# A change to a kernel

A Trainium2 kernel in Tile. Each change is traced through the code before it is run; then its result is given, and at the end why.

## The inputs

From the reference program:

~~~python
D_MODEL = 1024
BATCH = 1
SEQ = 1024
DEPTH = 2
DEC_BATCH = 8
DEC_SEQ = 8
PAST_LEN = 8192
PAGE_SIZE = 128
N_MIXERS = 2
N_CONV_LAYERS = (DEPTH + 1) // 2
N_SSM_LAYERS = DEPTH // 2
CONV_WIDTH = 31
GROUP_SIZE = 16
N_GROUPS = D_MODEL // GROUP_SIZE
STATE_DIM = 64
D_FF = int(math.ceil(8 * D_MODEL / 3 / 256)) * 256
EPS = 1e-6
DT_MIN = 1e-3
DT_MAX = 1e-1
kernel_name = "hybrid_conformer_conv_s5_decoder_step"
~~~

The reference program's inputs, by name, type and shape:

~~~text
x_prompt: float32 [1, 1024, 1024]
x_sample: float32 [8, 8, 1024]
cache_conv: float32 [1, 8, 30, 1024]
state_ssm_re: float32 [1, 8, 64, 64]
state_ssm_im: float32 [1, 8, 64, 64]
norm_mix: float32 [2, 1024]
norm_ffn: float32 [2, 1024]
norm_final: float32 [1024]
conv_w_pw1: float32 [1, 1024, 2048]
conv_b_pw1: float32 [1, 2048]
conv_w_dw: float32 [1, 31, 1024]
conv_b_dw: float32 [1, 1024]
conv_ln_g: float32 [1, 1024]
conv_ln_b: float32 [1, 1024]
conv_w_pw2: float32 [1, 1024, 1024]
ssm_lam_re: float32 [1, 64, 64]
ssm_lam_im: float32 [1, 64, 64]
ssm_log_dt: float32 [1, 64]
ssm_b_re: float32 [1, 64, 64, 16]
ssm_b_im: float32 [1, 64, 64, 16]
ssm_c_re: float32 [1, 64, 16, 64]
ssm_c_im: float32 [1, 64, 16, 64]
ssm_d: float32 [1, 1024]
ssm_w_glu: float32 [1, 1024, 2048]
ssm_b_glu: float32 [1, 2048]
ffn_w_gate: float32 [2, 1024, 2816]
ffn_w_up: float32 [2, 1024, 2816]
ffn_w_down: float32 [2, 2816, 1024]
~~~

## The kernel

This version passes the check below. Parts that the changes do not touch are left out, as marked.

~~~python
import math
from contextlib import ExitStack, contextmanager
import concourse.bass as bass
import concourse.tile as tile
from concourse import mybir
from concourse._compat import with_exitstack
F32 = mybir.dt.float32
F32R = mybir.dt.float32r
I32 = mybir.dt.int32
AF = mybir.ActivationFunctionType
ALU = mybir.AluOpType
P = 128
D = 1024
NFB = D // P
SEQ = 1024
NB, NS = 8, 8
L = 8
NCK = SEQ // L
NCOL = NB + NCK
NT = L * NCOL
DFF = 2816
NFF = DFF // P
# ... lines 23 to 25 left out
NM = 5
PADC = NM - 1
YLAG = 2
LAG = 2
G, C, PS = 64, 16, 64
# ... lines 31 to 37 stand in the diff
CH = ((0, 408), (408, 408), (816, 272))
HT, QT = NT // 2, NT // 4
NPR, NKP = NFF // 2, NFB // 2
K_GM0, K_GF0, K_GM1, K_GF1, K_GFIN = 0, 8, 16, 24, 32
K_B1V, K_B1G, K_BDW, K_LNG, K_LNB, K_BGV, K_BGG = 40, 48, 56, 64, 72, 80, 88
# ... lines 43 to 53 left out
def decoder_kernel(ctx: ExitStack, tc: tile.TileContext, A):
    nc = tc.nc
    V, S, PE, GP, SP = nc.vector, nc.scalar, nc.tensor, nc.gpsimd, nc.sync
    cpool = ctx.enter_context(tc.tile_pool(name="cpool", bufs=1))
    spool = ctx.enter_context(tc.tile_pool(name="spool", bufs=2))
    wpool = ctx.enter_context(tc.tile_pool(name="wpool", bufs=3))
# ... lines 60 to 62 left out
    dram = ctx.enter_context(tc.tile_pool(name="dram", bufs=1, space=bass.MemoryType.DRAM))
# ... lines 64 to 67 left out
    def big(name, dt=F32):
        return bpool.tile([P, NT], dt, tag="big", name=name)
    def claim(t):
        GP.memset(t[:, :1], 0.0)
    @contextmanager
    def later(n):
        at = tc.cur_priority
        tc.cur_priority = at + n
        yield
        tc.cur_priority = at
    def col(k, i=0):
        return cst[:, k + i : k + i + 1]
    def mm_bank(name):
        return psum.tile([P, 512], F32, tag="mm", name=name)
# ... lines 82 to 90 left out
        wh = wpool.tile([P, D], F32R, tag="wg", name=f"{name}h", bufs=6)
        S.activation(wh, w, AF.Copy)
        wl = wpool.tile([P, D], F32R, tag="wg", name=f"{name}l", bufs=6)
# ... lines 94 to 97 left out
    def product(ps, w, wcols, x, first, last, chunks=range(len(CH))):
        wh, wl = w[0][:, wcols], w[1][:, wcols]
        for i, (a, b) in enumerate(((wh, x[0]), (wh, x[1]), (wl, x[0]))):
            for c in chunks:
                o, n = CH[c]
                PE.matmul(ps[c][:, :n], a, b[:, o : o + n], start=first and i == 0, stop=last and i == 2)
    def kcols(k):
        return slice(k * P, (k + 1) * P)
    def split_scaled(x, gain, name):
        h = big(f"{name}h", F32R)
        S.activation(h, x, AF.Copy, scale=gain)
        lo = big(f"{name}l", F32R)
        V.scalar_tensor_tensor(lo, x, gain, h.bitcast(F32), op0=ALU.mult, op1=ALU.subtract)
# ... lines 111 to 117 left out
    def feature_sum(accs, o, n, scale, add, name):
        nb = n // TB
        ps = aux_bank(f"{name}ps")
# ... lines 121 to 129 left out
    def inv_sqrt(s, name, E=V, between=lambda: None):
# ... lines 131 to 133 left out
        for _ in range(3):
            E.tensor_mul(t, q, s)
            between()
            if E is V:
# ... lines 138 to 140 left out
            else:
                E.tensor_mul(t, t, q)
                E.tensor_scalar(t, t, -0.5, 1.5, op0=ALU.mult, op1=ALU.add)
                E.tensor_mul(q, q, t)
        return q
    def diagonal(q, o, n, name, place=big, E=V):
        dg = place(f"{name}dg")
        nb = n // TB
        E.tensor_mul(
            dg[:TB, :n].rearrange("p (c t) -> p c t", t=TB),
            ident[:TB, :TB].unsqueeze(1).to_broadcast([TB, nb, TB]),
# ... lines 152 to 159 stand in the diff
                PE.matmul(ps[:, :cn], ones[:TB], dg[:TB, co - o : co - o + cn], start=True, stop=True)
                S.activation(out[:, co - at : co - at + cn], ps[:, :cn], AF.Copy)
    def spread_steps(q, ps, o, n, name, E):
        dg = diagonal(q, o, n, name, E=E)
        for j in range(o // NCOL, (o + n) // NCOL):
            PE.matmul(
                ps[:, :NCOL],
                cst[:TB, K_RJ + L - j : K_RJ + L - j + P],
                dg[:TB, j * NCOL - o : (j + 1) * NCOL - o],
                start=o == HT and j == o // NCOL,
                stop=o == QT and j == (o + n) // NCOL - 1,
            )
    class SquareSum:
        def __init__(self, name, piece=big, pool=lambda fb, o: False):
            self.name, self.piece, self.pool, self.k = name, piece, pool, 0
            self.acc, self.begun = None, set()
        def add(self, x, fb, o=0, n=NT):
            c = slice(o, o + n)
            E = GP if self.pool(fb, o) else V
            if self.acc is None:
                self.acc = big(f"{self.name}acc")
            acc = self.acc[:, c]
            if o not in self.begun:
                self.begun.add(o)
                S.activation(acc, x[:, c], AF.Square)
            else:
# ... lines 186 to 192 stand in the diff
    xt = []
    SP.dma_start(cst, A["cst"])
    first_w = []
    for fb in range(NFB):
        t = big(f"x{fb}")
        SP.dma_start(t, A["xT"][fb * P : (fb + 1) * P])
        xt.append(t)
        if fb < 2:
            first_w.append(fetch_weight(A["pw1"][fb * NFB], f"p{'vg'[fb]}0"))
    xn = []
    for fb in range(NFB):
        xn.append(split_scaled(xt[fb], col(K_GM0, fb), f"c{fb}"))
        if fb < 2:
            first_w[fb] = split_weight(*first_w[fb])
    ss = SquareSum("r0")
    for fb in range(NFB):
        ss.add(xt[fb], fb)
    q = ss.inv(0, NT)
# ... lines 211 to 215 left out
    def ssm_parameters():
# ... lines 217 to 222 left out
        def small(keep=False, w=1):
# ... lines 224 to 226 left out
            place = next(p for p in scratch if p[1] + w <= NT // G)
# ... lines 228 to 257 left out
        V.tensor_scalar(q, q, magic, None, op0=ALU.subtract)
# ... lines 259 to 272 left out
        V.tensor_scalar(fh, fh, 768.0, None, op0=ALU.subtract)
# ... lines 274 to 282 left out
        V.tensor_scalar(tq, tr, magic, None, op0=ALU.add)
        V.tensor_scalar(tq, tq, magic, None, op0=ALU.subtract)
# ... lines 285 to 288 left out
        V.tensor_scalar(tq, tr, magic, None, op0=ALU.add)
        V.tensor_scalar(tq, tq, magic, None, op0=ALU.subtract)
# ... lines 291 to 297 left out
        den, inv, t1 = small(), small(), small()
# ... lines 299 to 307 left out
        V.tensor_scalar(zsf, zsf, col(K_SIG), None, op0=ALU.mult)
# ... lines 309 to 312 left out
        V.tensor_scalar(nr, ar, 1.0, None, op0=ALU.subtract)
# ... lines 314 to 325 left out
        V.tensor_scalar(t1, cfi, col(K_KI), None, op0=ALU.mult)
        V.scalar_tensor_tensor(kcr, cfr, col(K_KR), t1, op0=ALU.mult, op1=ALU.add)
        V.tensor_scalar(t1, cfr, col(K_KI), None, op0=ALU.mult)
        V.scalar_tensor_tensor(kci, cfi, col(K_KR), t1, op0=ALU.mult, op1=ALU.subtract)
# ... lines 330 to 353 left out
        ssm.update(Ar=Ar, Ai=Ai, m8=m8, zc=zc, zs=zs, kcr=kcr, kci=kci, p8=p8, q8=q8, e=e, et=et, ed=ed)
        for nm in ("v1", "w1", "tt", "tc", "ts"):
            ssm[nm] = [dram.tile([P, D], F32, name=f"st_{nm}{fb}") for fb in range(NFB)]
    def transpose_powers():
        e, et = ssm["e"], ssm["et"]
        for b in range(2):
            ps = aux_bank(f"et{b}")
# ... lines 361 to 372 left out
    def ssm_tables(pool, u):
        fb, half = u // 2, u % 2
# ... lines 375 to 403 left out
            bc = pool.tile([P, 5, GU, C], F32, tag="bc", name=f"bc{u}", bufs=1)
            xb = pool.tile([P, 3, GU, C], F32, tag="xb", name=f"xb{u}", bufs=1)
# ... lines 406 to 429 left out
        ps = aux_bank(f"kr{u}")
# ... lines 431 to 440 left out
        tt = buf()
        tv = tt[:, :512].rearrange("p (gc i) -> p gc i", i=L)
        V.tensor_scalar(tv, kv, col(K_MJ, 0), None, op0=ALU.mult)
# ... lines 444 to 448 left out
    def rotations(fb):
        gs = slice(fb * GF, (fb + 1) * GF)
        tcos, tsin, t1 = [big(f"rot{fb}_{i}") for i in range(3)]
        cv, sv, tmp = [t[:, :D].rearrange("p (g n) -> p g n", n=NCK) for t in (tcos, tsin, t1)]
        GP.tensor_copy(cv[:, :, 0], ssm["zc"][:, 0, gs])
        GP.tensor_copy(sv[:, :, 0], ssm["zs"][:, 0, gs])
        for lv in range(NLV):
            k = 1 << lv
            shp = [P, GF, k]
            ck = ssm["zc"][:, lv, gs].unsqueeze(2).to_broadcast(shp)
            sk = ssm["zs"][:, lv, gs].unsqueeze(2).to_broadcast(shp)
            c0, s0 = cv[:, :, :k], sv[:, :, :k]
            c1, s1 = cv[:, :, k : 2 * k], sv[:, :, k : 2 * k]
            ta = tmp[:, :, :k]
            GP.tensor_mul(c1, c0, ck)
            GP.tensor_mul(ta, s0, sk)
            GP.tensor_sub(c1, c1, ta)
            GP.tensor_mul(s1, s0, ck)
            GP.tensor_mul(ta, c0, sk)
            GP.tensor_add(s1, s1, ta)
        SP.dma_start(ssm["tc"][fb], tcos[:, :D])
        SP.dma_start(ssm["ts"][fb], tsin[:, :D])
    ASUM = {
# ... lines 472 to 479 left out
    BSUM = {
        1: ("11", "22", 1),
        2: ("11",),
        3: ("12", "22", -1),
        4: ("21", "11", -1),
        5: ("22",),
# ... lines 486 to 499 stand in the diff
                bo = bh * HT + s * QT
                mm = PE.matmul(
                    ps[s - at][:, :QT],
                    a[:, ah * an + ac : ah * an + ac + P],
                    b[:, bo : bo + QT],
                    start=first and i == 0,
                    stop=last and i == 2,
                )
        return mm
# ... lines 509 to 516 stand in the diff
            self.k += 1
            return self.pool.tile([P, HT], F32, tag="tmp", name=f"{self.name}t{self.k}", bufs=2)
        def feed(self, fb):
# ... lines 520 to 539 stand in the diff
                    self.combine(i, p)
        def before(self, i):
            if i == 4:
                self.some(4)
# ... lines 544 to 624 stand in the diff
            4: (("21", 1), ("11", 1)),
            2: (("21", 1), ("22", -1)),
            6: (("22", 1),),
            1: (("11", 1), ("22", 1)),
            3: (("12", 1), ("22", 1)),
# ... lines 630 to 634 left out
        def raw(side, w, p, i):
            pp = p // 2
            key = (side, w, pp, i if side == "b" and w in ("12", "21") else 0)
            n = 512 if side == "a" else HT
            if key not in kept:
                t = kept[key] = big(f"{name}{side}{w}_{pp}_{i}")
                m = min(2, NPR - 2 * pp)
# ... lines 642 to 652 left out
        def operands(i, p):
            last = i == order[-1]
# ... lines 655 to 657 left out
                ga = wpool.tile([P, D], F32R, tag="wg", name=f"{name}da{i}_{p}", bufs=6)
# ... lines 659 to 662 left out
            nm = f"{name}d{i}_{p}"
            operand(
                ga, 512, ASUM[i], lambda w: raw("a", w, p, i), GP,
                lambda: tp.tile([P, 512], F32, tag="ws", name=f"{nm}s", bufs=2),
            )
            operand(
                gb, HT, BSUM[i], lambda w: raw("b", w, p, i), GP if last and p % 2 else V,
                lambda: tp.tile([P, HT], F32, tag="bs", name=f"{nm}t", bufs=2),
# ... lines 671 to 679 left out
        def piece(nm):
            return tp.tile([P, HT], F32, tag="bs", name=nm, bufs=2)
        ss = SquareSum(f"{name}n", piece, lambda fb, o: o >= HT or fb % 2)
        def done(j, w, o=None, n=HT):
            fb = 2 * j + int(w[0]) - 1
            o = (int(w[1]) - 1) * HT if o is None else o
            if on_block is not None:
                on_block(fb, o, n)
            return fb, o
        xr, early, begun = [], [], {}
        for i in order[:-1]:
            ps = []
            for j in range(NJ):
                bank = mm_bank if j < 3 else aux_bank
                ps.append([bank(f"{name}d{i}_{j}_{s}") for s in range(2)])
            groups = [(0, 1)] + [(p,) for p in range(2, NPR - 2)] + [(NPR - 2, NPR - 1)]
            for g in groups:
                ops = begun.pop(i) if i in begun else [operands(i, p) for p in g]
# ... lines 698 to 704 stand in the diff
                        ss.add(xr[2 * j + 1], 2 * j + 1, HT, HT)
            if not xr:
                for fb in range(NFB):
                    xr.append(big(f"{name}xr{fb}"))
                    SP.dma_start(xr[fb], xd[layer][fb])
                xt[:] = xr
            k = order[order.index(i) + 1]
            if k != order[-1]:
                begun[k] = [operands(k, p) for p in groups[0]]
            for j in range(NJ):
                for s in range(2):
                    collect(i, j, ps[j][s], s)
                if i == 4:
                    done(j, "21")
                if i == 3:
                    done(j, "22")
# ... lines 721 to 726 left out
        if before_last is not None:
            before_last()
        i = order[-1]
        ops = early
        gens = []
        def follow(k, mm):
            with tc.issue_after(mm.ins):
                next(gens[k], None)
        def begin(o, mm):
            gens.append(on_chunk(ss, o, QT))
            follow(-1, mm)
        def outputs(k):
            for _ in gens[k]:
                pass
        bank = [mm_bank(f"{name}d{i}_{j}_0") for j in range(NJ)]
        for p in range(NPR):
            if p >= len(ops):
# ... lines 744 to 753 stand in the diff
            ss.piece = lambda nm: squares[s][:, j * QT : (j + 1) * QT]
            fb, o = done(j, "11", s * QT, QT)
            ss.add(xr[fb], fb, o, QT)
        for j in range(NJ):
            end(j, 0)
        bank = [mm_bank(f"{name}d{i}_{j}_1") for j in range(NJ)]
# ... lines 760 to 773 stand in the diff
        outputs(3)
    yt = []
    with tc.tile_pool(name="conv", bufs=2) as cv:
        def pointwise(fb):
            if fb == 0:
                wv, wg = first_w
            else:
                wv = load_weight(A["pw1"][fb], f"pv{fb}")
                wg = load_weight(A["pw1"][NFB + fb], f"pg{fb}")
            pv, pg = banks(f"pv{fb}"), banks(f"pg{fb}")
            if fb == 0:
                for k in range(NFB):
                    product(pv, wv, kcols(k), xn[k], k == 0, k == NFB - 1)
                    product(pg, wg, kcols(k), xn[k], k == 0, k == NFB - 1)
            else:
                for p, w in ((pv, wv), (pg, wg)):
# ... lines 790 to 808 left out
        def relayout(fb, v):
            f0 = slice(fb * P, (fb + 1) * P)
# ... lines 811 to 834 left out
        def depthwise(fb, uv, wr, y):
# ... lines 836 to 838 left out
            for h in range(2):
                ps = aux_bank(f"dw{fb}_{h}")
# ... lines 841 to 851 left out
                evac = S.activation(yu[:, h * 512 : (h + 1) * 512], ps, AF.Copy)
# ... lines 853 to 889 left out
        for fb in range(NFB + LAG):
# ... lines 891 to 901 left out
            if fb >= LAG:
                k = fb - LAG
                evac = depthwise(k, *staged[k])
# ... lines 905 to 908 left out
    with tc.tile_pool(name="lnp", bufs=2) as lp:
        def chunk_tile(tag, name, bufs=2):
# ... lines 911 to 921 left out
        def sums(o, n):
            nb = n // TB
            ps = aux_bank(f"ln{o}")
            for i, x in enumerate((ln["s"], ln["q"])):
                for k in range(nb):
                    at = i * nb + k
                    b = o + k * TB
                    mm = PE.matmul(ps[:TB, at : at + 1], x[:, b : b + TB], ones[:, 0:1], start=True, stop=True)
                    if o > 0 or i + k > 0:
                        tc.keep_in_program_order(mm)
            var, sm = [lp.tile([TB, nb], F32, tag="ls", name=f"ls{o}_{i}", bufs=6) for i in range(2)]
            V.tensor_scalar(sm, ps[:TB, :nb], 1.0 / D, None, op0=ALU.mult)
            V.tensor_scalar(var, ps[:TB, nb : 2 * nb], 1.0 / D, EPS, op0=ALU.mult, op1=ALU.add)
            return var, sm
        def scales(o, n, var, sm, between):
# ... lines 937 to 939 left out
            between()
            q = inv_sqrt(var, f"lv{o}", between=between)
            V.tensor_mul(sm, sm, q)
            out = []
            for nm, t in (("r", q), ("m", sm)):
# ... lines 945 to 950 stand in the diff
            def low(fb):
                h, lo = yn[fb]
                V.tensor_sub(lo[:, c], yt[fb][:, c], h[:, c].bitcast(F32))
            last = [None, None]
            for fb in range(NFB):
                y = yt[fb][:, c]
                if fb > 1:
                    with tc.issue_after(last[fb % 2].ins):
# ... lines 959 to 961 left out
                last[fb % 2] = V.tensor_sub(y, y, lm[:, :n])
                S.activation(y, y, AF.Silu, bias=col(K_LNB, fb), scale=col(K_LNG, fb))
                S.activation(yn[fb][0][:, c], y, AF.Copy)
# ... lines 965 to 975 left out
        for _ in work:
            pass
    xt = []
    with ExitStack() as st:
        mix, tp, tab = [st.enter_context(tc.tile_pool(name=nm, bufs=2)) for nm in ("mix0", "up0", "tab")]
        ahead = 3
        p2w = [load_weight(A["pw2"][fb], f"pw2_{fb}") for fb in range(ahead)]
        p2p = [[None] * len(CH) for _ in range(ahead)]
        for ci in range(len(CH)):
            for fb in range(ahead):
                p2p[fb][ci] = mm_bank(f"p2_{fb}_{ci}")
            for k in range(NFB):
                for fb in range(ahead):
                    product(p2p[fb], p2w[fb], kcols(k), yn[k], k == 0, k == NFB - 1, (ci,))
            if ci == 0:
                for fb in range(NFB):
                    xt.append(big(f"xr{fb}"))
                    SP.dma_start(xt[fb], A["xT"][fb * P : (fb + 1) * P])
            for fb in range(ahead):
                o, n = CH[ci]
# ... lines 996 to 1002 stand in the diff
            t = xt[fb]
            w = load_weight(A["pw2"][fb], f"pw2_{fb}")
            ps = banks(f"p2_{fb}")
            for k in range(NFB):
                product(ps, w, kcols(k), yn[k], k == 0, k == NFB - 1)
# ... lines 1008 to 1031 stand in the diff
            stash[fb][nm] = t
    hs = [dram.tile([P, L, NCOL], F32, name=f"hs{fb}") for fb in range(NFB)]
    rsu = cpool.tile([P, NCOL], F32, name="rsu")
    step_ps = []
    def store_x(fb, o, n):
        js = slice(o // NCOL, (o + n) // NCOL)
        SP.dma_start(hs[fb][:, js], xt[fb][:, o : o + n].rearrange("p (j n) -> p j n", n=NCOL))
    def step_scales(ss, o, n):
        E = V if o == QT else GP
        q = ss.inv(o, n, E)
        V.tensor_copy(prev[:, o // TB : (o + n) // TB], q)
        yield
        if not step_ps:
# ... lines 1045 to 1054 stand in the diff
        s0 = sm.tile([P, G, NB], F32, tag="s0", name="s0", bufs=1)
# ... lines 1056 to 1063 stand in the diff
                V.tensor_copy(rsu, step_ps[0][:, :NCOL])
            else:
                GP.tensor_mul(su[fb], su[fb], rsu.unsqueeze(1).to_broadcast([P, GF, NCOL]))
            st = stash[fb]
            v1 = st["v1"][:, :D].rearrange("p (g h q) -> p g h q", h=2, q=PS)
            v1s = big(f"v1s{fb}")
            v1x = v1s[:, :D].rearrange("p (g h q) -> p g h q", h=2, q=PS)
            w1 = st["w1"]
            w1s = big(f"w1s{fb}")
            for i in range(2):
                S.activation(v1x[:, :, i], v1[:, :, 1 - i], AF.Copy)
                S.activation(w1s[i * PS : (i + 1) * PS, :D], w1[(1 - i) * PS : (2 - i) * PS, :D], AF.Copy)
            st.update(v1v=v1, v1x=v1x, w1s=w1s)
        halves = {}
        def state_inputs(fb, hf):
            st, uv = stash[fb], su[fb]
            pst = aux_bank(f"pq{fb}_{hf}")
            p1 = [mm_bank(f"p1_{fb}_{hf}_{pr}") for pr in range(2)]
            halves[fb, hf] = p1, pst
            for k in range(GU):
                gl = hf * GU + k
                p1v = p1[k // 2][:, : 2 * NCOL].rearrange("p (g n) -> p g n", g=2)
                PE.matmul(
                    p1v[:, k % 2], st["v1v"][:, gl].rearrange("p h q -> p (h q)"), uv[:, gl], start=True, stop=True
                )
                PE.matmul(
                    pst[:, k * NCK : (k + 1) * NCK],
                    st["v1x"][:, gl].rearrange("p h q -> p (h q)"),
                    uv[:, gl, NB:],
                    start=True,
                    stop=True,
                )
# ... lines 1096 to 1114 left out
            V.tensor_mul(rt[:, :512], pst, st["ts"][:, o : o + 512])
# ... lines 1116 to 1133 left out
        def outputs(fb, hf, yu):
            st, uv = stash[fb], su[fb]
            cwv, swv = halves.pop((fb, hf))
            for pr in range(2):
                py = (mm_bank if pr == 0 else aux_bank)(f"py{fb}_{hf}_{pr}")
                pyv = py[:, : 2 * NCOL].rearrange("p (g n) -> p g n", g=2)
                for i in range(2):
                    k = pr * 2 + i
                    gl = hf * GU + k
                    gc = slice(gl * P, (gl + 1) * P)
                    PE.matmul(pyv[:, i], st["tt"][:, gc], uv[:, gl], start=True, stop=False)
                    PE.matmul(pyv[:, i], st["w1"][:, gc], cwv[:, k, :NCOL], start=False, stop=False)
                    PE.matmul(pyv[:, i], st["w1s"][:, gc], swv[:, k, :NCOL], start=False, stop=True)
                gl = hf * GU + pr * 2
                S.activation(yu[:, gl * NCOL : (gl + 2) * NCOL], py[:, : 2 * NCOL], AF.Gelu_apprx_tanh)
        gs = [dram.tile([P, L, NCOL], F32, name=f"gs{fb}") for fb in range(NFB)]
        def store_y(fb, yu):
            S.dma_start(gs[fb].rearrange("(g c) i n -> (c i) g n", g=GF), yu.rearrange("p (g n) -> p g n", g=GF))
        def load_y(fb):
            y = big(f"sy{fb}")
            SP.dma_start(y.rearrange("p (j n) -> p j n", j=L), gs[fb])
            return y
        def halved(fb, y):
            h, lo = big(f"g{fb}h", F32R), big(f"g{fb}l", F32R)
            S.activation(h, y, AF.Copy)
            GP.tensor_sub(lo, y, h.bitcast(F32))
            return h, lo
# ... lines 1161 to 1196 stand in the diff
        V.tensor_add(fx, fx, fc)
        SP.dma_start(A["stp"], fx)
        s0x = sm.tile([P, G, NB], F32, tag="s0x", name="s0x", bufs=1)
        SP.dma_start(s0x, A["s0x"])
        shp = [P, G, NB]
# ... lines 1202 to 1205 left out
        SP.dma_start(A["sts"], s0)
    with ExitStack() as st:
        mix, tp = [st.enter_context(tc.tile_pool(name=nm, bufs=2)) for nm in ("mix1", "up1")]
        xt = []
        for fb in range(NFB):
            t = big(f"xg{fb}")
            SP.dma_start(t, hs[fb].rearrange("p j n -> p (j n)"))
            xt.append(t)
            wv = load_weight(A["glu"][fb], f"gv{fb}")
            if fb == 0:
                wg, pg, done = wg0, pg0, NFB - YLAG
# ... lines 1217 to 1231 stand in the diff
            for p, (o, n) in zip(pv, CH):
                V.scalar_tensor_tensor(
                    sg[:, o : o + n], p[:, :n], col(K_BGV, fb), sg[:, o : o + n], op0=ALU.add, op1=ALU.mult
                )
            V.tensor_add(xt[fb], xt[fb], sg)
# ... lines 1237 to 1245 stand in the diff
        q = ss.inv(o, n)
        yield
        def place(nm):
            return fin.tile([P, HT], F32, tag="bs", name=nm, bufs=2)
        dg = diagonal(q, o, n, f"fin{o}", place)
        ps = aux_bank(f"fin{o}")
        PE.matmul(ps[:, :n], ones[:TB], dg[:TB, :n], start=True, stop=True)
        S.activation(rs[:, :n], ps[:, :n], AF.Copy)
        share = {HT: 4, HT + QT: 4, 0: 2}.get(o, 1)
        w = 2 if o == QT else 4
        yield
        for fb0 in range(0, NFB, w):
            y = big(f"o{fb0}_{o}")[:, : w * n].rearrange("p (f n) -> p f n", f=w)
            for k in range(w):
                fb = fb0 + k
                if fb < share:
                    S.activation(y[:, k], xt[fb][:, o : o + n], AF.Copy, scale=col(K_GFIN, fb))
# ... lines 1263 to 1270 left out
    with tc.tile_pool(name="down1", bufs=2) as fin:
# ... lines 1272 to 1279 left out
def _layout(i):
# ... lines 1281 to 1284 left out
    xs = i["x_sample"].transpose(2, 1, 0)
# ... lines 1286 to 1296 left out
    def up(w):
# ... lines 1298 to 1346 left out
    gain = np.broadcast_to(i["norm_mix"][1].reshape(1, G, 1, C), (1, G, PS, C))
    bc = np.concatenate([b, c, gain]).reshape(5, NU, GU, PS, C).transpose(1, 3, 0, 2, 4)
# ... lines 1349 to 1384 left out
~~~

## The check

Each version is built for the chip and then run in the instruction-level simulator with its race detector on. The run must end, and the outputs must be finite and agree with the reference within bounds. A version can fail by a data race, a semaphore race, a deadlock, NaN or inf, wrong values, a read of memory that it has not written, or a refusal by the build. The simulator fills memory that was never written with NaN and refuses most reads of bytes that still belong to an earlier tile. Tile gives a tile its slot at its first write; tiles of one tag take their slots in the order in which the code first writes them, while other ready work may be reordered; a deadlock over slots is found when the kernel is built.

## Change 1, to the kernel above

~~~diff
--- before.py
+++ after.py
@@ -31,7 +31,7 @@
 GF = P // C
 GU = GF // 2
 NU = G // GU
-TU = (0, 2)
+TU = 5
 NLV = 7
 EPS = 1e-6
 TB = 68
@@ -152,8 +152,8 @@
             q[:, :nb].unsqueeze(2).to_broadcast([TB, nb, TB]),
         )
         return dg
-    def spread(q, out, o, n, name, place=big, at=0):
-        dg = diagonal(q, o, n, name, place)
+    def spread(q, out, o, n, name, place=big, at=0, E=V):
+        dg = diagonal(q, o, n, name, place, E)
         for i, (co, cn) in enumerate(CH):
             if o <= co < o + n:
                 ps = aux_bank(f"{name}p{i}")
@@ -186,7 +186,7 @@
                 self.k += 1
                 t = self.piece(f"{self.name}sq{self.k}")
                 S.activation(t[:, :n], x[:, c], AF.Square)
-                E.tensor_add(acc, acc, t[:, :n])
+                self.last = E.tensor_add(acc, acc, t[:, :n])
         def inv(self, o, n, E=V):
             nm = f"{self.name}_{o}"
             return inv_sqrt(feature_sum([self.acc], o, n, 1.0 / D, EPS, nm), nm, E)
@@ -486,14 +486,14 @@
         6: ("11", "12", 1),
         7: ("21", "22", 1),
     }
-    def operand(out, n, spec, get, E, temp):
+    def operand(out, n, spec, get, E, temp, EL=V):
         x = get(spec[0])
         if len(spec) > 1:
             t = temp()
             (E.tensor_add if spec[2] > 0 else E.tensor_sub)(t, x, get(spec[1]))
             x = t
         S.activation(out[:, :n], x, AF.Copy)
-        V.tensor_sub(out[:, n : 2 * n], x, out[:, :n].bitcast(F32))
+        EL.tensor_sub(out[:, n : 2 * n], x, out[:, :n].bitcast(F32))
     def halfprod(ps, a, ac, an, b, first, last, subs=(0, 1), at=0):
         for i, (ah, bh) in enumerate(((0, 0), (0, 1), (1, 0))):
             for s in subs:
@@ -509,8 +509,8 @@
     xd = [[dram.tile([P, NT], F32, name=f"xd{i}_{fb}") for fb in range(NFB)] for i in range(2)]
     td = [[dram.tile([P, 2, NT], F32, name=f"td{i}_{q}") for q in range(NPR)] for i in range(2)]
     class Mixed:
-        def __init__(self, layer, gain, name, scale, pool):
-            self.layer, self.gain, self.name, self.scale, self.pool = layer, gain, name, scale, pool
+        def __init__(self, layer, gain, name, scale, pool, early):
+            self.layer, self.gain, self.name, self.scale, self.pool, self.early = layer, gain, name, scale, pool, early
             self.k, self.xs, self.b, self.ratio = 0, [], {}, None
             self.ss = SquareSum(name, self.temp, lambda fb, o: fb < NFB - 2)
         def temp(self, nm=""):
@@ -520,20 +520,26 @@
             x = xt[fb]
             SP.dma_start(xd[self.layer][fb], x)
             t = x if fb < NFB - 2 else big(f"{self.name}xs{fb}")
+            self.xs.append(t)
             squares = lambda: [self.ss.add(x, fb, o, HT) for o in (0, HT)]
             if t is x:
                 squares()
-            V.scalar_tensor_tensor(t, x, col(self.gain, fb), self.scale, op0=ALU.mult, op1=ALU.mult)
-            self.xs.append(t)
-            if fb % 2 and fb < NFB - 1:
-                self.combine(4, fb // 2)
+            for o, n in ((0, HT), (HT, HT)) if fb == NFB - 1 else ((0, NT),):
+                c = slice(o, o + n)
+                V.scalar_tensor_tensor(t[:, c], x[:, c], col(self.gain, fb), self.scale[:, c], op0=ALU.mult, op1=ALU.mult)
+                if fb % 2 and o == 0:
+                    self.combine(4, fb // 2)
+            if fb % 2 == 0 and fb // 2 in self.early:
+                self.combine(2, fb // 2)
             if t is not x:
                 squares()
         def combine(self, i, p):
             def get(w):
                 return self.xs[2 * p + int(w[0]) - 1][:, (int(w[1]) - 1) * HT : int(w[1]) * HT]
             self.b[i, p] = big(f"{self.name}b{i}_{p}", F32R)
-            operand(self.b[i, p], HT, BSUM[i], get, V if p == NKP - 1 or p % 2 and i != 4 else GP, self.temp)
+            spent = i in (6, 7) and p < NKP - 1
+            E = V if p == NKP - 1 or p % 2 and i != 4 else GP
+            operand(self.b[i, p], HT, BSUM[i], get, E, (lambda: get(BSUM[i][0])) if spent else self.temp)
         def some(self, i):
             for p in range(NKP):
                 if (i, p) not in self.b:
@@ -544,81 +550,111 @@
                 self.some(2)
         def after(self, i, last):
             if i == 4:
-                self.some(3)
-                self.sums_after = last
-            elif i == 2:
-                with tc.issue_after(self.sums_after.ins):
-                    q = self.ss.inv(0, NT)
+                self.some(5)
+                with tc.issue_after(last.ins):
+                    self.q = self.ss.inv(0, NT)
                 t = spool.tile([TB, NT // TB], F32, tag="st", name=f"{self.name}ratio", bufs=8)
                 V.reciprocal(t, prev)
-                V.tensor_mul(q, q, t)
+                V.tensor_mul(self.q, self.q, t)
+            elif i == 2:
+                self.some(3)
                 self.ratio = big(f"{self.name}r")
+                claim(self.ratio)
+            elif i == 5:
                 with tc.issue_after(last.ins):
-                    spread(q, self.ratio, 0, NT, f"{self.name}r")
-                self.some(5)
-            for p in {3: (0,), 5: range(1, NKP)}.get(i, ()):
+                    spread(self.q, self.ratio, 0, NT, f"{self.name}r", E=GP)
+            for p in {5: (0,), 3: range(1, NKP)}.get(i, ()):
                 for k in (1, 6, 7):
                     self.combine(k, p)
-    def ffn_up(layer, name, mixed, tp, extra=None):
+    def ffn_up(layer, name, mixed, tp, temp, extra=None):
         comb = mixed.b
         shares = {
             4: (("21", 1, 1, 0), ("11", 1, 1, 0)),
             2: (("21", 1, 0, 1), ("22", -1, 1, 0)),
-            3: (("12", 1, 1, 0), ("22", 1, 0, 0)),
-            5: (("12", 1, 0, 1), ("11", -1, 0, 0)),
+            5: (("12", 1, 1, 0), ("11", -1, 0, 0)),
+            3: (("12", 1, 0, 1), ("22", 1, 0, 0)),
             1: (("22", 1, 0, 0), ("11", 1, 0, 0)),
             6: (("22", 1, 0, 1),),
             7: (("11", 1, 0, 1),),
         }
-        def seven(kind, q, c, done, first=False):
-            raw = {}
-            nm = f"{name}{kind}{q}"
-            for k, h in enumerate((("11", "22"), ("21", "12"))):
-                w = wpool.tile([P, D], F32, tag="w", name=f"{nm}_{k}", bufs=3)
-                SP.dma_start(w, A[kind][layer, q, :, k * D : (k + 1) * D])
-                for i, b in enumerate(h):
-                    raw[b] = w[:, i * 512 : (i + 1) * 512]
+        def seven(q, *works, first=False):
+            raws = []
+            for kind, _, _ in works:
+                raw = {}
+                raws.append(raw)
+                for k, h in enumerate((("11", "22"), ("21", "12"))):
+                    if first and kind == "up" and k == 1:
+                        for i, b in enumerate(h):
+                            raw[b] = temp()[:, :512]
+                            SP.dma_start(raw[b], A[kind][layer, q, :, D + i * 512 : D + (i + 1) * 512])
+                        continue
+                    w = wpool.tile([P, D], F32, tag="w", name=f"{name}{kind}{q}_{k}", bufs=3)
+                    SP.dma_start(w, A[kind][layer, q, :, k * D : (k + 1) * D])
+                    for i, b in enumerate(h):
+                        raw[b] = w[:, i * 512 : (i + 1) * 512]
+            complete = []
             for i, share in shares.items():
-                g = wpool.tile([P, D], F32R, tag="wg", name=f"{nm}a{i}", bufs=6)
-                operand(g, 512, ASUM[i], raw.get, GP, lambda: tp.tile([P, 512], F32, tag="ws", name=f"{nm}s{i}", bufs=2))
-                ps = [mm_bank(f"{nm}m{i}_{s}") for s in range(2)]
                 if first:
                     mixed.before(i)
-                for p in range(NKP):
-                    mm = halfprod(ps, g, p * P, 512, comb[i, p], p == 0, p == NKP - 1)
+                for (kind, c, done), raw in zip(works, raws):
+                    nm = f"{name}{kind}{q}"
+                    g = wpool.tile([P, D], F32R, tag="wg", name=f"{nm}a{i}", bufs=6)
+                    operand(
+                        g, 512, ASUM[i], raw.get, GP,
+                        lambda: tp.tile([P, 512], F32, tag="ws", name=f"{nm}s{i}", bufs=2),
+                        GP if first and kind == "up" and i in (3, 6, 7) else V,
+                    )
+                    ps = [mm_bank(f"{nm}m{i}_{s}") for s in range(2)]
+                    for p in range(NKP):
+                        mm = halfprod(ps, g, p * P, 512, comb[i, p], p == 0, p == NKP - 1)
+                    for w, sign, begin, last in share:
+                        for s in range(2):
+                            t, m = c[w][:, s * QT : (s + 1) * QT], ps[s][:, :QT]
+                            if begin:
+                                S.activation(t, m, AF.Copy, scale=float(sign))
+                            else:
+                                evac = (V.tensor_add if sign > 0 else V.tensor_sub)(t, t, m)
+                        if last:
+                            complete.append((done, w))
                 if first:
                     mixed.after(i, mm)
-                for w, sign, begin, last in share:
-                    for s in range(2):
-                        t, m = c[w][:, s * QT : (s + 1) * QT], ps[s][:, :QT]
-                        if begin:
-                            S.activation(t, m, AF.Copy, scale=float(sign))
-                        else:
-                            (V.tensor_add if sign > 0 else V.tensor_sub)(t, t, m)
-                    if last:
+                if i != 2 or not first:
+                    for done, w in complete:
                         done(w)
+                    complete = []
+            return evac
         for q in range(NPR):
             t0, t1 = big(f"{name}t{q}_0"), big(f"{name}t{q}_1")
             c = {"11": t0[:, :HT], "12": t0[:, HT:], "21": t1[:, :HT], "22": t1[:, HT:]}
             def gated(w):
                 o = (int(w[1]) - 1) * HT
                 r = mixed.ratio[:, o : o + HT]
-                GP.tensor_mul(c[w], c[w], r)
+                E = V if q == 0 and w == "21" else GP
+                E.tensor_mul(c[w], c[w], r)
                 S.activation(c[w], c[w], AF.Silu)
-                GP.tensor_mul(c[w], c[w], r)
-            seven("gate", q, c, gated, q == 0)
-            if extra is not None:
-                extra(2 * q)
+                E.tensor_mul(c[w], c[w], r)
+            def product(w):
+                (V if w[0] == "1" else GP).tensor_mul(c[w], c[w], u[w])
+            gate = "gate", c, gated
+            if q > 0:
+                evac = seven(q, gate)
+                if extra is not None:
+                    extra(2 * q, prior)
+                prior = evac
             t = big(f"{name}u{q}")
             u = {"21": t[:, :HT], "12": t[:, HT:]}
-            u.update({w: mixed.temp() for w in ("11", "22")})
-            def product(w):
-                (V if w[0] == "1" else GP).tensor_mul(c[w], c[w], u[w])
-            seven("up", q, u, product)
+            u.update({w: (mixed.temp if q > 0 else temp)() for w in ("11", "22")})
+            up = "up", u, product
+            if q == 0:
+                prior = seven(q, gate, up, first=True)
+            else:
+                evac = seven(q, up)
             SP.dma_start(td[layer][q][:, 0], t0)
             SP.dma_start(td[layer][q][:, 1], t1)
-            if extra is not None:
-                extra(2 * q + 1)
+            if q > 0:
+                if extra is not None:
+                    extra(2 * q + 1, prior)
+                prior = evac
     def ffn_down(layer, name, on_chunk, on_block, before_last, tp):
         order = (2, 4, 6, 1, 3, 5, 7)
         into = {
@@ -698,7 +734,7 @@
                 for j in range(NJ):
                     for p, (ga, gb) in zip(g, ops):
                         halfprod(ps[j], ga, j * P, 512, gb, p == 0, p == NPR - 1)
-                if i == order[-2] and g[0] >= 5:
+                if i == order[-2] and g[0] >= 3:
                     early.append(operands(order[-1], len(early)))
                 if i == order[-2] and g[0] == 2:
                     for j in range(NJ):
@@ -744,10 +780,12 @@
                 ops.append(operands(i, p))
             for j in range(NJ):
                 mm = halfprod([bank[j]], ops[p][0], j * P, 512, ops[p][1], p == 0, p == NPR - 1, (0,))
-            if p in (5, 6):
-                begin(HT + (p - 5) * QT, mm)
-        follow(0, mm)
-        follow(1, mm)
+            at = (5, 10) if layer == 0 else (5, 10)
+            for k in range(2):
+                if p == at[0] + k:
+                    begin(HT + k * QT, mm)
+                if p == min(at[1] + k, NPR - 1):
+                    follow(k, mm)
         squares = [big(f"{name}sq_{s}") for s in range(2)]
         def end(j, s):
             collect(i, j, bank[j], s)
@@ -760,14 +798,15 @@
         for j in range(NJ):
             for p in range(NPR):
                 mm = halfprod([bank[j]], ops[p][0], j * P, 512, ops[p][1], p == 0, p == NPR - 1, (1,), 1)
+            if j == 0:
+                begin(0, mm)
+                with later(200):
+                    outputs(0)
+                    outputs(1)
             if j < NJ - 1:
                 end(j, 1)
-            if j == 0:
-                begin(0, mm)
             if j == 1:
                 follow(2, mm)
-                outputs(0)
-                outputs(1)
         end(NJ - 1, 1)
         begin(QT, mm)
         outputs(2)
@@ -945,6 +984,8 @@
                 out.append(chunk_tile(f"ln{nm}", f"ln{nm}{o}", 2))
                 spread(t, out[-1], o, n, f"l{nm}{o}", lambda x: chunk_tile("dg", x), o)
             return out
+        for fb in range(NFB - 2, NFB):
+            rotations(fb)
         yn = [(big(f"n{fb}h", F32R), big(f"n{fb}l", F32R)) for fb in range(NFB)]
         def apply(o, n, lr, lm):
             c = slice(o, o + n)
@@ -996,7 +1037,7 @@
                 V.tensor_add(xt[fb][:, o : o + n], xt[fb][:, o : o + n], p2p[fb][ci][:, :n])
         scale0 = big("scale0")
         spread(prev, scale0, 0, NT, "scale0")
-        mixed = Mixed(0, K_GF0, "f0", scale0, mix)
+        mixed = Mixed(0, K_GF0, "f0", scale0, mix, (0, 1, 2))
         for fb in range(ahead):
             mixed.feed(fb)
         for fb in range(ahead, NFB):
@@ -1008,24 +1049,22 @@
             for p, (o, n) in zip(ps, CH):
                 V.tensor_add(t[:, o : o + n], t[:, o : o + n], p[:, :n])
             mixed.feed(fb)
-            if fb < ahead + 2:
-                rotations(NFB - 2 + fb - ahead)
-            if fb == ahead:
-                for u in range(TU[0], TU[1]):
-                    with later(1000):
-                        for _ in ssm_tables(tab, u):
-                            pass
-        def tables(f):
-            if f < NU - TU[1]:
-                for _ in ssm_tables(tab, f + TU[1]):
-                    pass
-        ffn_up(0, "f0", mixed, tp, tables)
+        def tables(f, after):
+            if TU <= f < NU + TU:
+                with tc.issue_after(after.ins):
+                    for _ in ssm_tables(tab, f - TU):
+                        pass
+        ffn_up(0, "f0", mixed, tp, lambda: tab.tile([P, 576], F32, tag="b", name="u0", bufs=5)[:, :HT], tables)
     stash = {}
-    def load_stash(fb):
+    turn = [*range(1, NFB, 2), *range(0, NFB, 2)]
+    def load_stash(at):
+        fb = turn[at]
         stash[fb] = {}
         for nm in ("v1", "w1", "tt", "tc", "ts"):
-            if fb >= 3 and nm in ("tc", "ts"):
+            if at >= 3 and nm in ("tc", "ts") or at == 1 and nm in ("tt", "tc", "ts"):
                 t = wpool.tile([P, D], F32, tag="wg", name=f"ld_{nm}{fb}", bufs=6)
+            elif at == 1:
+                t = wpool.tile([P, D], F32, tag="w", name=f"ld_{nm}{fb}", bufs=3)
             else:
                 t = big(f"ld_{nm}{fb}")
             SP.dma_start(t[:, :D], ssm[nm][fb])
@@ -1045,10 +1084,10 @@
             step_ps.append(aux_bank("steps"))
         spread_steps(q, step_ps[0], o, n, f"steps{o}", E)
     with tc.tile_pool(name="down0", bufs=2) as tp:
-        ffn_down(0, "f0", step_scales, store_x, lambda: load_stash(0), tp)
-    yn = []
+        ffn_down(0, "f0", step_scales, store_x, lambda: [load_stash(fb) for fb in range(2)], tp)
     su = {}
-    def load_u(fb):
+    def load_u(at):
+        fb = turn[at]
         su[fb] = big(f"su{fb}").rearrange("p (g n) -> p g n", g=GF)
         return SP.dma_start(su[fb], hs[fb].rearrange("(g c) j n -> (c j) g n", g=GF))
     with tc.tile_pool(name="ssm", bufs=6) as sm:
@@ -1056,8 +1095,9 @@
         pend = sm.tile([P, G, NB], F32, tag="pend", name="pend", bufs=1)
         fc = sm.tile([P, G], F32, tag="fc", name="fc", bufs=1)
         fs = sm.tile([P, G], F32, tag="fs", name="fs", bufs=1)
-        def swapped(fb):
-            if fb == 0:
+        def swapped(at):
+            fb = turn[at]
+            if at == 0:
                 for h in range(2):
                     x = su[fb][:, h * GU : (h + 1) * GU]
                     V.tensor_mul(x, x, step_ps[0][:, :NCOL].unsqueeze(1).to_broadcast([P, GU, NCOL]))
@@ -1161,36 +1201,37 @@
         first = load_u(0)
         swapped(0)
         with tc.issue_after(first.ins):
-            load_stash(1)
             load_u(1)
             SP.dma_start(s0, A["s0"])
             wg0 = fetch_weight(A["glu"][NFB], "gg0")
         swapped(1)
         wg0 = split_weight(*wg0)
         pg0 = banks("gg0")
-        state_inputs(0, 0)
-        for fb in range(NFB):
-            if fb + 2 < NFB:
-                load_u(fb + 2)
-                load_stash(fb + 2)
-            if fb > 0:
-                y = load_y(fb - 1)
+        state_inputs(turn[0], 0)
+        yn = {}
+        for at, fb in enumerate(turn):
+            if at + 2 < NFB:
+                load_u(at + 2)
+                load_stash(at + 2)
+            if at > 0:
+                y = load_y(turn[at - 1])
             yu = big(f"syu{fb}")
             for hf in range(2):
                 states(fb, hf)
                 if hf == 0:
                     state_inputs(fb, 1)
-                elif fb + 1 < NFB:
-                    state_inputs(fb + 1, 0)
+                elif at + 1 < NFB:
+                    state_inputs(turn[at + 1], 0)
                 outputs(fb, hf, yu)
             store_y(fb, yu)
-            if fb + 2 < NFB:
-                swapped(fb + 2)
-            if fb > 0:
-                yn.append(halved(fb - 1, y))
-            if fb >= YLAG:
-                product(pg0, wg0, kcols(fb - YLAG), yn[fb - YLAG], fb == YLAG, False)
-        yn.append(halved(NFB - 1, load_y(NFB - 1)))
+            if at + 2 < NFB:
+                swapped(at + 2)
+            if at > 0:
+                yn[turn[at - 1]] = halved(turn[at - 1], y)
+            if at >= YLAG:
+                k = turn[at - YLAG]
+                product(pg0, wg0, kcols(k), yn[k], at == YLAG, False)
+        yn[turn[-1]] = halved(turn[-1], load_y(turn[-1]))
         fx = sm.tile([P, G], F32, tag="fx", name="fx", bufs=1)
         for i in range(2):
             V.tensor_copy(fx[i * PS : (i + 1) * PS], fs[(1 - i) * PS : (2 - i) * PS])
@@ -1217,15 +1258,12 @@
             else:
                 wg, pg, done = load_weight(A["glu"][NFB + fb], f"gg{fb}"), banks(f"gg{fb}"), 0
             pv = banks(f"gv{fb}")
-            for k in range(done):
-                if fb == 0:
-                    product(pv, wv, kcols(k), yn[k], k == 0, False)
-                else:
-                    product(pg, wg, kcols(k), yn[k], k == 0, k == NFB - 1)
-            for k in range(done, NFB):
-                product(pg, wg, kcols(k), yn[k], k == 0, k == NFB - 1)
-            for k in range(done if fb == 0 else 0, NFB):
-                product(pv, wv, kcols(k), yn[k], k == 0, k == NFB - 1)
+            def part(p, w, ks):
+                for k in ks:
+                    product(p, w, kcols(k), yn[k], k == turn[0], k == turn[-1])
+            part(pv, wv, turn[:done])
+            part(pg, wg, turn[done:])
+            part(pv, wv, turn[done:])
             sg = big(f"gs_{fb}")
             for p, (o, n) in zip(pg, CH):
                 S.activation(sg[:, o : o + n], p[:, :n], AF.Sigmoid, bias=col(K_BGG, fb))
@@ -1237,9 +1275,9 @@
             if fb == 0:
                 scale1 = big("scale1")
                 spread(prev, scale1, 0, NT, "scale1")
-                mixed = Mixed(1, K_GF1, "f1", scale1, mix)
+                mixed = Mixed(1, K_GF1, "f1", scale1, mix, (0, 1, 2, 3))
             mixed.feed(fb)
-        ffn_up(1, "f1", mixed, tp)
+        ffn_up(1, "f1", mixed, tp, lambda: tp.tile([P, HT], F32, tag="u0", name="u0", bufs=4))
     def finish(ss, o, n):
         rs = big(f"fin{o}r")
         claim(rs)
~~~

### Trace

1. Hunks in order.
   - `TU` becomes 5.
   - `spread` gains `E`; `SquareSum.add` keeps `self.last`; `operand` gains `EL`.
   - `Mixed` gains `early`, half-wise scaling of the last block, and in-place temporaries for products 6 and 7.
   - `after` moves the inverse to product 4 and the spread to 5, and adds the ratio claim at 2.
   - `seven` handles gate and up together for q = 0.
   - `ffn_down` takes more early operands and moves `begin(0)` and `outputs`.
   - Two `rotations` move into the layer-norm pool.
   - Tables start later, with an `issue_after` edge.
   - The SSM runs in `turn` order, with stash 1 in tags `w` and `wg`; `yn` becomes a dict and `part` replaces the product loops.

2. Product order. `shares` now runs 4, 2, 5, 3, 1, 6, 7. Block 11 begins at 4, loses 5, gains 1, and ends at 7. Block 12 begins at 5 and ends at 3. Block 21 begins at 4 and ends at 2. Block 22 begins at 2 with sign -1, gains 3 and 1, and ends at 6. Each block has one `begin`, and it comes first. The sums are the same sets as before.

3. Does each `comb[i, p]` exist before its matmul? `before(4)` runs `some(4)` and `some(2)`. `after(4)` runs `some(5)`, `after(2)` runs `some(3)`. `after(5)` builds 1, 6, 7 for p = 0, and `after(3)` for p = 1..3. Product 1 follows 3 in `shares`, so every key is present.

4. In-place sums. For p = 0, `spent` makes product 6 write x11 + x12 over the 11 half of xs[0], and product 7 write 21 + 22 over xs[1]. Could a later sum read the spoiled 11 or 21? Readers of 11 are 1, 2, 4 and 6; readers of 21 are 4 and 7. Sums 2 and 4 are complete for all p before product 4, and the tuple `(1, 6, 7)` places 1 first. The squares for blocks 0..5 and the `xd` store are issued in `feed` before the scaling. Tile tracks these overlaps, and `ffn_down` reloads x from `xd`. Nothing reads the spoiled halves.

5. `feed`. `self.xs.append(t)` now precedes the combines. For fb = 7 the trips are o = 0 and o = 544; `combine(4, 3)` runs at o = 0 and reads "21" and "11", both first halves: xs[7][:, :544], just scaled, and xs[6]. For fb = 0, `combine(2, 0)` needs only "11" of xs[0]. All reads follow their writes.

6. Ratio. `self.q` is made in `after(4)`, `claim` writes one column in `after(2)`, and `spread` fills 1088 columns in `after(5)`. Does `gated("21")`, complete at product 2, read it too early? `if i != 2 or not first` holds `complete` until product 5, whose `mixed.after` is called before the `done` calls. In the list, gated 21 precedes product 21. `E=GP` touches only `ident`, `q` and an SBUF tile; PSUM is read by `S.activation`. This satisfies the Trainium skill's PSUM page, which bars GpSimd from PSUM.

7. First-round slots. Tag `w` has 3 buffers: gate k = 0 and 1, and up k = 0, make 3; up k = 1 takes two `temp()` tiles. With u's 11 and 22, four temporaries are live: against `bufs=5` in layer 0 and `bufs=4` in layer 1. The slice `temp()[:, :512]` fits 544 columns. Layer 1's `u0` adds 4 x 2176 = 8704 B, while layer 0's `tab` pool holds at least 5 x 2304 = 11520 B that layer 1 lacks, so `u0` has room.

8. The `big` tag. At the last combine, live tiles are 27 operands and xs[7], then 28 operands, with the ratio, t0, t1 and u: 32, one more than before because u is now live early. The `bufs` of `bpool` is in left-out lines, so this margin stays open. It is a residual risk of deadlock.

9. Operand legality. `EL=GP` writes F32R from SBUF float32, as `halved` does. `gated` on V for q = 0, "21" is SBUF only. PSUM evacuations stay on S and V.

10. Tables. `extra` is called for f = 2..21, with `prior` set by q = 0 before q = 1 uses it. `TU <= f < 21` selects f = 5..20, hence u = 0..15: all sixteen. The last `evac` comes from product 7, whose `begin` is 0, so it is bound.

11. `ffn_down`. Groups are (0,1), (2), ..., (8), (9,10); `g[0] >= 3` gives seven early operands. The allocation lines for the last product are left out, so their slots cannot be counted. `at = (5, 10)`: `begin` at p = 5 and 6; `follow(0)` and `follow(1)` both at p = 10, as formerly after the loop.

12. `begin(0)` before `end(0, 1)`. Does `inv(0, 272)` miss squares? All `end(j, 0)` ran in the preceding loop and cover columns 0..271; `end(0, 1)` covers 272..543. The step generators still run HT, HT+QT, 0, QT, so `start` and `stop` in the `steps` bank hold. `outputs(0)` comes after the two `next` calls on generator 0, and its `big` tiles precede those of QT in code order.

13. SSM order. `turn` is 1, 3, 5, 7, 0, 2, 4, 6. `load_u`, `load_stash` and `swapped` map `at` to fb; `states`, `state_inputs` and `outputs` take fb. Parts of `states` are left out; its printed access uses per-fb stash keys. The first `swapped` still has `at == 0` and writes `rsu` before later readers.

14. Tag `wg` there: stash 1 holds 3 and `wg0` 2, one free of 6. At `at` = 1, `load_stash(3)` wants 2: `tc` takes the free slot, `ts` waits for stash 1's release by the states and outputs of `turn[1]`. Do those need stash 3? They read stash 1 and stash 2 only, so the wait ends. Tag `w`: stash 1's v1 and w1 leave one of 3 for another tile.

15. `part`. `pg0` receives turn[0..5] in the SSM, with `start` at `at == YLAG`; `part(pg, wg, turn[6:])` ends with k == turn[-1]. `pv` gets turn[:6] then turn[6:]. For fb > 0, `done` is 0 and both run whole. Every key of `yn` is set, the last by `yn[turn[-1]]`.

16. `rotations` for 6 and 7 now run before the layer-norm `yn`; `zc` and `zs` were live later in the old code. Their DRAM stores precede the stash loads.

17. Weighing: no printed line breaks values, ordering or operand rules. The riskiest new access is the in-place write over xs for products 6 and 7, closed by `some(5)`, `some(3)` and the order `(1, 6, 7)`. The open risk is `big` and `wg` slot pressure, which would show as a deadlock. The forecast is a pass.

Verdict before the run: it passes the check (chance of passing: 73 in 100).

### Result

The version passed the check.

## Why change 1 passed

A near version deadlocked:

~~~text
DeadlockException: Deadlock detected!
Tile bc1_5764 (needed by I-5766, InstDMACopy from kernel.py::407) is waiting for a slot of tag 'bc' of pool 'tab' (bufs=1); all of that tag's slots are held by bc0_5463.
Tile xb1_5765 (needed by I-5786, InstTensorTensor from kernel.py::433) is waiting for a slot of tag 'xb' of pool 'tab' (bufs=1); all of that tag's slots are held by xb0_5464.
Tile f0up0_1_4303 (needed by I-4304, InstDMACopy from kernel.py::584) is waiting for a slot of tag 'w' of pool 'wpool' (bufs=3); all of that tag's slots are held by f0gate0_0_4297, f0gate0_1_4299, f0up0_0_4301.
[cut]
~~~

From that version to this one (the hunks that bear on the fault; 20 others are left out):

~~~diff
--- before.py
+++ after.py
@@ -581,4 +584,9 @@
                 raws.append(raw)
                 for k, h in enumerate((("11", "22"), ("21", "12"))):
+                    if first and kind == "up" and k == 1:
+                        for i, b in enumerate(h):
+                            raw[b] = temp()[:, :512]
+                            SP.dma_start(raw[b], A[kind][layer, q, :, D + i * 512 : D + (i + 1) * 512])
+                        continue
                     w = wpool.tile([P, D], F32, tag="w", name=f"{name}{kind}{q}_{k}", bufs=3)
                     SP.dma_start(w, A[kind][layer, q, :, k * D : (k + 1) * D])
@@ -1258,7 +1276,7 @@
                 scale1 = big("scale1")
                 spread(prev, scale1, 0, NT, "scale1")
-                mixed = Mixed(1, K_GF1, "f1", scale1, mix, ())
+                mixed = Mixed(1, K_GF1, "f1", scale1, mix, (0, 1, 2, 3))
             mixed.feed(fb)
-        ffn_up(1, "f1", mixed, tp, lambda: tp.tile([P, HT], F32, tag="u0", name="u0", bufs=2))
+        ffn_up(1, "f1", mixed, tp, lambda: tp.tile([P, HT], F32, tag="u0", name="u0", bufs=4))
     def finish(ss, o, n):
         rs = big(f"fin{o}r")
~~~

The place most likely to break is the first round, q = 0. Here `seven(q, gate, up, first=True)` alternates gate and up inside each product, so four raw half-weights are wanted at once. Tag `w` has `bufs=3`.

The near version allocated all four from `w`. Its message names `f0up0_1` waiting while the slots are held by `f0gate0_0`, `f0gate0_1` and `f0up0_0`. The gate tiles serve later products too, and those come after up operands in the written order of tag `wg`. Likely this closes the cycle: gate cannot finish and free a slot until up has `f0up0_1`. The contents of `ASUM` are left out.

The `bc1` and `xb1` waits, on `bc0` and `xb0`, are likely downstream; the printed part of the message does not say which later reader keeps `bc0` and `xb0` held.

This version loads up's second half with `raw[b] = temp()[:, :512]`, so `w` needs exactly 3. The two raw tiles join u's "11" and "22": four temporaries. Layer 0 takes them from tag `b` with `bufs=5`, and layer 1 from `u0`, raised from 2 to `bufs=4`.

The deciding rule is in the section "The check" and in the message: a tile waits until its tag has a free slot, and a cycle is found at build. The near version gave no program, so the chip is not involved.

The trace in hindsight. Step 7 decided it: 3 tiles in `w`, four temporaries against 5 and 4. It did not say that a fourth `w` tile would deadlock.

Step 17 is false in "closed by `some(5)`, `some(3)`": products 5 and 3 read "22" and "12", "22", never the spoiled "11" or "21". The protection is that sums 2 and 4 are complete for all p before product 4, plus the order `(1, 6, 7)`, as step 4 had it.

The pass settles step 8's open `big` margin, step 11's uncounted early slots and step 14's `wg` wait, all three of which rested partly on left-out lines.

To carry over. When two work streams that ran one after the other are interleaved, count the tiles of each tag that are live together against its `bufs`, including the tag that the overflow is moved to.
